# A change to a kernel

A Trainium2 kernel in Tile. Each change is traced through the code before it is run; then its result is given, and at the end why.

## The inputs

From the reference program:

~~~python
D_MODEL = 1024
BATCH = 1
SEQ = 1024
DEPTH = 1
ML_WIDTH = D_MODEL
ML_HEADS = 4
ML_HEAD_DIM = ML_WIDTH // ML_HEADS
ML_CHUNK = 128
CONV_WIDTH = 5
DA_WIDTH = D_MODEL
DA_HEADS = 8
DA_V_DIM = DA_WIDTH // DA_HEADS
DA_QK_DIM = DA_V_DIM // 2
Q_BLOCK = 128
ROPE_THETA = 10000.0
NORM_EPS = 1e-6
SEG_SIZES = (ML_WIDTH,) * 5 + (4 * ML_HEADS,) + (DA_WIDTH,) * 4 + (D_MODEL,) * 2
PROJ_WIDTH = sum(SEG_SIZES)
kernel_name = "hybrid_mlstm_diffattn_gated_block"
_drawn_inputs = setup_inputs
def setup_inputs(seed: int = 0) -> dict:
    key = jax.random.key(seed)
    ks = jax.random.split(key, 14)
    f32 = jnp.float32
    x = jax.random.normal(ks[0], (BATCH, SEQ, D_MODEL), f32)
    positions = (jnp.arange(SEQ, dtype=jnp.int32)[None, :]
                 + jax.random.randint(ks[1], (BATCH, 1), 0, 1024, dtype=jnp.int32))
    norm_g = 1.0 + 0.02 * jax.random.normal(ks[2], (DEPTH, D_MODEL), f32)
    w_in = jax.random.normal(ks[3], (DEPTH, D_MODEL, PROJ_WIDTH), f32) * D_MODEL ** -0.5
    zeros_h = jnp.zeros((ML_HEADS,), f32)
    f_off = jnp.linspace(3.0, 6.0, ML_HEADS, dtype=f32)
    gate_offsets = jnp.stack([zeros_h, f_off, zeros_h, f_off])
    ml_gate_b = 0.1 * jax.random.normal(ks[4], (DEPTH, 4, ML_HEADS), f32) + gate_offsets[None]
    ml_conv_w = jax.random.normal(ks[5], (DEPTH, CONV_WIDTH, 2 * ML_WIDTH), f32) * CONV_WIDTH ** -0.5
    ml_norm_g = 1.0 + 0.02 * jax.random.normal(ks[6], (DEPTH, ML_HEADS, ML_HEAD_DIM), f32)
    da_lambda = 0.1 * jax.random.normal(ks[7], (DEPTH, 4, DA_QK_DIM), f32)
    da_subln_g = 1.0 + 0.02 * jax.random.normal(ks[8], (DEPTH, DA_V_DIM), f32)
    gate_b = 0.02 * jax.random.normal(ks[9], (DEPTH, 2, D_MODEL), f32)
    w_branch_a = jax.random.normal(ks[10], (DEPTH, ML_WIDTH, D_MODEL), f32) * ML_WIDTH ** -0.5
    w_branch_b = jax.random.normal(ks[11], (DEPTH, DA_WIDTH, D_MODEL), f32) * DA_WIDTH ** -0.5
    w_out = jax.random.normal(ks[12], (DEPTH, D_MODEL, D_MODEL), f32) * D_MODEL ** -0.5
    final_g = 1.0 + 0.02 * jax.random.normal(ks[13], (D_MODEL,), f32)
    return {"x": x, "positions": positions, "norm_g": norm_g, "w_in": w_in,
            "ml_gate_b": ml_gate_b, "ml_conv_w": ml_conv_w, "ml_norm_g": ml_norm_g,
            "da_lambda": da_lambda, "da_subln_g": da_subln_g, "gate_b": gate_b,
            "w_branch_a": w_branch_a, "w_branch_b": w_branch_b, "w_out": w_out,
            "final_g": final_g}
def setup_inputs(seed=0):
    import zlib
    import numpy as np
    out = dict(_drawn_inputs(seed))
    spreads = {}
    factors = {'norm_g': 4.497, 'ml_norm_g': 8.0, 'da_subln_g': 8.0, 'gate_b': 8.0, 'final_g': 2.741}
    for name, (base, spread) in spreads.items():
        noise = np.random.default_rng([zlib.crc32(name.encode()), seed]).standard_normal(out[name].shape)
        drawn = base * np.exp(spread * noise) if base else spread * noise
        out[name] = __import__('jax').numpy.asarray(drawn.astype(out[name].dtype))
    for name, factor in factors.items():
        out[name] = (out[name] * factor).astype(out[name].dtype)
    return out
~~~

## The kernel

This version passes the check below. Parts that the changes do not touch are left out, as marked.

~~~python
import numpy as np
import concourse.bass as bass
import concourse.tile as tile
from concourse import mybir
from concourse.masks import make_identity
F32 = mybir.dt.float32
F32R = mybir.dt.float32r
I32 = mybir.dt.int32
AF = mybir.ActivationFunctionType
ALU = mybir.AluOpType
AX = mybir.AxisListType
S = 1024
D = 1024
EPS = 1e-6
NH_A, DH = 4, 256
NH_B = 8
L = 256
NC = S // L
NB = L // 128
LAMBDA_INIT = 0.8 - 0.6 * float(np.exp(-0.0))
OFF = dict(aq=0, ak=1024, av=2048, ao=3072, az=4096, ag=5120, bq=5136, bk=6160, bv=7184, bz=8208, ga=9232, gb=10256)
PI = float(np.pi)
def two_pi_parts():
    full = 2.0 * np.pi
    p1 = np.floor(full * 2.0 ** 9) / 2.0 ** 9
    p2 = np.floor((full - p1) * 2.0 ** 21) / 2.0 ** 21
    p3 = float(np.float32(full - p1 - p2))
    return float(p1), float(p2), p3
INF = 1.0e9
FILL = (2, 0, 0, 0, 0, 0, 0, 3, 3, 1, 1, 0, 1, 0)
MM = 0.214
TP = 0.109
LAG = dict(Th=2.5, Sh=1.7, PVh=4.9, Mh=8.3, Fh=4.5, qk=5.3, T=6.8, PV=3.9, M=0.3, F=1.4, TTh=2.0, TT=1.8, POh=1.0,
           PO=1.5, Wh=2.4, W=22.0, STh=2.1, ST=4.9, th=1.7, t=4.5, aq=1.4, outh=8.1, out=30.4, G=3.9)
class Unit:
    __slots__ = ("cost", "fn", "keys", "tag", "hold", "name", "after", "lane")
    def __init__(self, cost, fn, keys=(), tag=None, hold=0.0, name=None, after=(), lane=0):
        self.cost, self.fn, self.keys = cost, fn, keys
        self.tag, self.hold, self.name, self.after, self.lane = tag, hold, name, after, lane
def wide(t):
    return t.rearrange("p k e -> p (k e)").rearrange("p (k e) -> p k e", e=256)
class Weaver:
    def __init__(self):
        self.now, self.free, self.ends, self.banks, self.out, self.coming = 0.0, {}, {}, {}, [], set()
    def ready(self, u):
        t = 0.0
        for n, d in u.after:
            t = max(t, self.ends.get(n, INF if n in self.coming else 0.0) + d)
        if u.tag:
            held = sorted(self.free.get(u.tag, []))
            n = self.banks.get(u.tag, 1)
            if len(held) >= n:
                t = max(t, held[-n])
        return t
    def put(self, u):
        self.now = max(self.now, self.ready(u)) + u.cost
        if u.tag:
            self.free[u.tag] = (self.free.get(u.tag, []) + [self.now + u.hold])[-8:]
        if u.name:
            self.ends[u.name] = self.now
        self.out.append(u)
    def add(self, *units):
        for u in units:
            self.put(u)
    def weave(self, *lists):
        lanes = {}
        for i, un in enumerate(lists):
            total, c = sum(u.cost for u in un) or 1.0, 0.0
            for u in un:
                lanes.setdefault((i, u.lane), []).append((c / total, u))
                c += u.cost
        self.coming = {u.name for un in lists for u in un if u.name}
        heads = list(lanes.values())
        while heads:
            best = min(heads, key=lambda l: (max(self.ready(l[0][1]), self.now), l[0][0]))
            u = best.pop(0)[1]
            self.put(u)
            self.coming.discard(u.name)
            heads = [l for l in heads if l]
class Block:
    def __init__(self, tc, A):
        self.tc, self.nc, self.A = tc, tc.nc, A
        nc = self.nc
        self.v, self.a, self.p, self.t, self.q = nc.vector, nc.scalar, nc.gpsimd, nc.tensor, nc.sync
        self.wt = {}
        self.raws = {}
        for n in ("w1", "w2", "wy", "wr"):
            setattr(self, n, _Late(self, "_" + n))
        self.gc = {}
    def mm(self, out, pairs):
        n = len(pairs)
        for i, (l, r) in enumerate(pairs):
            self.t.matmul(out, lhsT=l, rhs=r, start=(i == 0), stop=(i == n - 1))
    def tr(self, out, in_):
        k = in_.shape[0]
        self.t.transpose(out, in_, self.ident[0:k, 0:k])
    def rsqrt(self, pool, ssq, scale, bias, name, bufs=1):
        shp = list(ssq.shape)
        t = lambda n: pool.tile(shp, F32, name=f"{name}_{n}", tag=f"rsq{n}{shp[1]}", bufs=bufs)
        val, y, w = t("v"), t("y"), t("w")
        if isinstance(bias, float):
            self.v.tensor_scalar(out=val, in0=ssq, scalar1=scale, scalar2=bias, op0=ALU.mult, op1=ALU.add)
        else:
            self.v.scalar_tensor_tensor(out=val, in0=ssq, scalar=scale, in1=bias, op0=ALU.mult, op1=ALU.add)
        self.p.tensor_tensor(out=y, in0=val, in1=self.mhalf[:, 0:shp[1]], op=ALU.pow)
        self.v.tensor_tensor(out=w, in0=y, in1=y, op=ALU.mult)
        self.v.tensor_tensor(out=w, in0=w, in1=val, op=ALU.mult)
        self.v.tensor_scalar(out=w, in0=w, scalar1=-0.5, scalar2=1.5, op0=ALU.mult, op1=ALU.add)
        self.v.tensor_tensor(out=y, in0=y, in1=w, op=ALU.mult)
        return y
    def col_src(self, key):
        kind = key[0]
        if kind == "w_in":
            return self.A["w_in"][0][:, key[1]:key[1] + 128]
        return self.A[kind][0][:, key[1]:key[1] + 128]
    def load_raw(self, key):
        if key in self.raws:
            return self.raws[key]
        raw = self.wpool.tile([128, 8, 128], F32, name="raw", tag="raw")
        if key[0] == "ag":
            src = self.A["w_in"][0][:, OFF["ag"]:OFF["ag"] + 16]
            self.q.dma_start(out=raw[:, :, 0:16], in_=src.rearrange("(k p) e -> p k e", p=128))
        elif key[0] in ("av", "bv"):
            o = OFF[key[0]] + 256 * key[1]
            src = self.A["w_in"][0][512 * key[2]:512 * key[2] + 512, o:o + 256]
            self.q.dma_start(out=wide(raw), in_=src.rearrange("(k p) e -> p k e", p=128))
        else:
            self.q.dma_start(out=raw, in_=self.col_src(key).rearrange("(k p) e -> p k e", p=128))
        self.raws[key] = raw
        return raw
    def load_w(self, key):
        if key in self.wt:
            return
        wH = self.wpool.tile([128, 8, 128], F32R, name="wH", tag="wH")
        wL = self.wpool.tile([128, 8, 128], F32R, name="wL", tag="wL")
        wHf = wH.bitcast(F32)
        if key[0] == "rope":
            _, h, half = key
            for i, seg in enumerate(("bq", "bk")):
                raw = self.load_raw(("w_in", OFF[seg] + h * 128))
                src = raw.rearrange("p k (j t i) -> p k j t i", j=2, t=2)[:, :, :, half, :]
                c = slice(64 * i, 64 * i + 64)
                vw = lambda x: x[:, :, c].rearrange("p k (j i) -> p k j i", j=2)
                self.a.copy(vw(wH), src)
                self.p.tensor_tensor(out=vw(wL), in0=src, in1=vw(wHf), op=ALU.subtract)
        elif key[0] == "ag":
            raw = self.load_raw(key)[:, :, 0:16]
            self.p.memset(wHf[:, :, 16:32], 0.0)
            self.a.copy(wH[:, :, 0:16], raw)
            self.p.tensor_tensor(out=wH[:, :, 32:48], in0=raw, in1=wHf[:, :, 0:16], op=ALU.subtract)
            del self.raws[key]
        else:
            raw = self.load_raw(key)
            self.a.copy(wH, raw)
            self.p.tensor_tensor(out=wL, in0=raw, in1=wHf, op=ALU.subtract)
            del self.raws[key]
        self.wt[key] = (wH, wL)
    def run(self, units):
        order = []
        for u in units:
            for k in u.keys:
                if k not in order:
                    order.append(k)
        last = {}
        for i, u in enumerate(units):
            for k in u.keys:
                last[k] = i
        nxt = 0
        for i, u in enumerate(units):
            if u.keys:
                need = max(order.index(k) for k in u.keys) + 1
                while nxt < len(order) and (nxt <= need or nxt == need + 1 and len(self.wt) < 3):
                    self.load_w(order[nxt])
                    nxt += 1
            u.fn()
            for k in u.keys:
                if last[k] == i:
                    del self.wt[k]
    PIECES = 8
    def proj(self, key, half, done, H=None, name=None):
        box = {}
        step = 24 // self.PIECES
        def piece(i):
            if i == 0:
                box["ps"] = self.psA.tile([128, 512], F32, name="pj", tag="pj", bufs=2)
            ps, (wH, wL) = box["ps"], self.wt[key]
            rows = H or (lambda k: (self.hH[half][:, k, :], self.hL[half][:, k, :]))
            for n in range(i * step, (i + 1) * step):
                k, m = n // 3, n % 3
                rH, rL = rows(k)
                l, r = ((wH, rH), (wH, rL), (wL, rH))[m]
                self.t.matmul(ps, lhsT=l[:, k, :], rhs=r, start=(n == 0), stop=(n == 23))
            if i == self.PIECES - 1:
                done(ps)
        un = [Unit(MM * step, lambda i=i: piece(i), (key,)) for i in range(self.PIECES)]
        un[-1].name = name
        return un
    def v_units(self, seg, n, done, after=()):
        box = {}
        def piece(s2, g):
            if g == 0:
                box["ps"] = self.psA.tile([128, 2, 256], F32, name="pj", tag="pj", bufs=2)
            ps = box["ps"]
            i, kh, k0 = g // 4, (g // 2) % 2, 2 * (g % 2)
            wH, wL = (wide(x) for x in self.wt[(seg, n, kh)])
            s = 2 * s2 + i
            c = slice((s % 4) * 128, (s % 4) * 128 + 128)
            for k in range(k0, k0 + 2):
                hH, hL = (x[s // 4][:, 4 * kh + k, c] for x in (self.hH, self.hL))
                for m, (l, r) in enumerate(((hH, wH), (hL, wH), (hH, wL))):
                    self.t.matmul(ps[:, i, :], lhsT=l, rhs=r[:, k, :], start=(kh == 0 and k == 0 and m == 0),
                                  stop=(kh == 1 and k == 3 and m == 2))
            if g == 7:
                done(s2, ps)
        return [Unit(6 * TP, lambda s2=s2, g=g: piece(s2, g), ((seg, n, (g // 2) % 2),), after=after)
                for s2 in range(4) for g in range(8)]
    def bank(self, tag, shape=(128, 512)):
        return self.psB.tile(list(shape), F32, name=tag, tag=tag, bufs=self.banks[tag])
    def load_small(self, pool):
        A, q, cp = self.A, self.a, self.const
        self.posi = pool.tile([8, 128], I32, name="posi")
        q.dma_start(out=self.posi, in_=A["positions"].rearrange("o (t c) -> (o t) c", c=128))
        self.inv = pool.tile([128, 32], F32, name="inv")
        q.dma_start(out=self.inv, in_=A["inv_freq"].broadcast_to([128, 32]))
        self.gin = pool.tile([8, 128], F32, name="gin")
        q.dma_start(out=self.gin, in_=A["norm_g"].rearrange("o (t c) -> (o t) c", c=128))
    def load_rest(self, pool):
        A, q, cp = self.A, self.q, self.const
        self.rows = rows = pool.tile([105, 128], F32, name="rows")
        q.dma_start(out=rows[0:16], in_=A["gate_b"].rearrange("o g (t c) -> (o g t) c", c=128))
        q.dma_start(out=rows[16:24], in_=A["ml_norm_g"].rearrange("o n (t c) -> (o n t) c", c=128))
        q.dma_start(out=rows[24:104], in_=A["ml_conv_w"].rearrange("o j (t c) -> (o j t) c", c=128))
        q.dma_start(out=rows[104:105], in_=A["da_subln_g"])
        self.lp = pool.tile([128, 4, 64], F32, name="lp")
        q.dma_start(out=self.lp, in_=A["da_lambda"].rearrange("o g c -> o (g c)").broadcast_to([128, 256])
                    .rearrange("p (g c) -> p g c", g=4))
        self.bias16 = cp.tile([16, 1], F32, name="bias16")
        q.dma_start(out=self.bias16, in_=A["ml_gate_b"].rearrange("o g (n u) -> (o g n) u", u=1))
    def norm_gain(self):
        ps = self.bank("T")
        self.tr(ps[:, 0:8], self.gin)
        self.g_in = self.const.tile([128, 8], F32, name="g_in")
        self.v.tensor_copy(self.g_in, ps[:, 0:8])
    def params(self):
        v, cp = self.v, self.const
        ps = self.bank("T")
        self.tr(ps[:, 0:105], self.rows)
        cols = cp.tile([128, 105], F32, name="cols")
        v.tensor_copy(cols, ps[:, 0:105])
        self.gbh = cp.tile([128, 16], F32, name="gbh")
        v.tensor_scalar(out=self.gbh, in0=cols[:, 0:16], scalar1=0.5, scalar2=None, op0=ALU.mult)
        self.mlg = cp.tile([128, 8], F32, name="mlg")
        v.tensor_scalar(out=self.mlg, in0=cols[:, 16:24], scalar1=0.25, scalar2=None, op0=ALU.mult)
        self.conv = cols[:, 24:104]
        self.subln = cols[:, 104:105]
    def load_x(self, pool, half):
        if half == 0:
            self.xs = []
        for i in range(4 * half, 4 * half + 4):
            t = pool.tile([128, D], F32, name=f"x{i}")
            self.q.dma_start(out=t, in_=self.A["x"][0][i * 128:(i + 1) * 128, :])
            self.xs.append(t)
    def norm_x(self, pool, i):
        x = self.xs[i]
        ssq = pool.tile([128, 1], F32, name="ssqx", bufs=2)
        sq = pool.tile([128, D], F32, name="sq", bufs=2)
        self.a.activation(out=sq, in_=x, func=AF.Square, accum_out=ssq)
        rs = self.rsqrt(pool, ssq, 1.0 / D, EPS, f"rs{i}", bufs=2)
        self.v.tensor_scalar(out=x, in0=x, scalar1=rs[:, 0:1], scalar2=None, op0=ALU.mult)
    def transpose_block(self, i):
        if i == 0:
            pj = [self.psA.tile([128, 512], F32, name="pj", tag="pj", bufs=2) for _ in range(2)]
            self.xps = pj + [self.bank("T") for _ in range(6)]
        for k in range(8):
            self.tr(self.xps[k][:, i * 128:(i + 1) * 128], self.xs[i][:, k * 128:(k + 1) * 128])
    def transpose_x(self, k):
        ps = self.bank("T")
        for i in range(4):
            self.tr(ps[:, i * 128:(i + 1) * 128], self.xs[4 + i][:, k * 128:(k + 1) * 128])
        self.split_h(1, k, ps)
    def split_h(self, half, k, ps):
        g = self.g_in[:, k:k + 1]
        self.a.mul(self.hH[half][:, k, :], ps, g)
        self.v.scalar_tensor_tensor(out=self.hL[half][:, k, :], in0=ps, scalar=g,
                                    in1=self.hH[half][:, k, :].bitcast(F32), op0=ALU.mult, op1=ALU.subtract)
    def lam(self, pool):
        v, a = self.v, self.a
        lp = self.lp
        pr = pool.tile([128, 2, 64], F32, name="pr")
        v.tensor_tensor(out=pr, in0=lp[:, 0::2, :], in1=lp[:, 1::2, :], op=ALU.mult)
        sm = pool.tile([128, 2], F32, name="sm")
        v.tensor_reduce(out=sm, in_=pr, axis=AX.X, op=ALU.add)
        v_e = pool.tile([128, 2], F32, name="v_e")
        a.activation(out=v_e, in_=sm, func=AF.Exp)
        self.nlam = self.const.tile([128, 1], F32, name="nlam")
        v.scalar_tensor_tensor(out=self.nlam, in0=v_e[:, 1:2], scalar=-LAMBDA_INIT, in1=v_e[:, 0:1],
                               op0=ALU.add, op1=ALU.subtract)
    def angles(self, pool):
        v, a = self.v, self.a
        posf = pool.tile([8, 128], F32, name="posf")
# ... lines 301 to 303 left out
        pos = pool.tile([128, 8], F32, name="pos")
        v.tensor_copy(pos, ps[:, 0:8])
        t3 = lambda n: pool.tile([128, 8, 32], F32, name=n)
# ... lines 307 to 327 left out
        scol = pool.tile([128, 1], F32, name="scol")
# ... lines 329 to 332 left out
        for src in (cs, sn):
            rep = pool.tile([128, 8, 4, 32], F32, name="rep", bufs=2)
            v.tensor_copy(rep, src.unsqueeze(2).broadcast_to([128, 8, 4, 32]))
            self.reps.append(rep)
    def tables(self, i, g):
        if g == 0:
            t = self.tab.tile([128, S], F32, name=("cosT", "sinT")[i])
            setattr(self, ("cosT", "sinT")[i], t)
        dst = getattr(self, ("cosT", "sinT")[i])
        ps = self.bank("T")
        for k in range(4):
            self.tr(ps[:, k * 128:(k + 1) * 128], self.reps[i][:, 4 * g + k].rearrange("p a b -> p (a b)"))
        self.v.tensor_scalar(out=dst[:, g * 512:(g + 1) * 512], in0=ps, scalar1=self.scol[:, 0:1], scalar2=None, op0=ALU.mult)
    def ml_gates(self):
        A, v, a, p, q = self.A, self.v, self.a, self.p, self.q
        cp, pool = self.const, self.w2
        X = {}
        def load():
            X["hm"] = hm = pool.tile([128, 8, DH], F32, name="hm", tag="hm", bufs=1)
            X["sm"] = sm = pool.tile([128, S], F32, name="gb0", tag="gb0", bufs=1)
            X["slots"] = [hm[0:64, i, 0:L] for i in range(8)]
            X["used"] = 0
        def small(w):
            X["used"] += w
            return X["sm"][0:64, X["used"] - w:X["used"]]
        def products(half, part):
            if part == 0:
                X["ps"] = self.psA.tile([128, 512], F32, name="pj", tag="pj", bufs=2)
            if half == 0 and part == 0:
                X["gts"] = self.wpool.tile([128, 8, 128], F32, name="gts", tag="raw").rearrange("p k e -> p (k e)")[0:16]
# ... lines 363 to 374 left out
        def rows():
            gd = self.dram.tile([16, S], F32, name="gd")
# ... lines 377 to 407 left out
            gg = self.dram.tile([2, 4 * NC, L], F32, name="gg")
# ... lines 409 to 454 left out
        def columns():
            for nm, src in X["out"].items():
# ... lines 457 to 459 left out
                dst = cp.tile([128, 4 * NC, NB, 2], F32, name="gc_" + nm)
# ... lines 461 to 466 left out
            self.dec = cp.tile([128, 2, 32], F32, name="dec128")
# ... lines 468 to 473 left out
    def gate_units(self, seg, i):
        key = ("w_in", OFF[seg] + 128 * i)
        idx = (0 if seg == "ga" else 8) + i
        def done(half, ps):
            t = self.wpool.tile([128, 512], F32, name="gt", tag="gt")
            self.a.activation(out=t, in_=ps, func=AF.Tanh, scale=0.5, bias=self.gbh[:, idx:idx + 1])
            self.q.dma_start(out=self.tg[seg][i][:, half * 512:(half + 1) * 512], in_=t)
        return sum((self.proj(key, half, lambda ps, half=half: done(half, ps)) for half in range(2)), [])
    def da_proj(self, h, st):
        A, v, a, p, q = self.A, self.v, self.a, self.p, self.q
# ... lines 484 to 486 left out
        def first(half, pa):
            c = slice(half * 512, (half + 1) * 512)
            m = [w1.tile([128, 512], F32, name=f"m{i}", tag=f"m{i}", bufs=1) for i in range(2)]
            st["m"] = m
            v.tensor_tensor(out=m[0], in0=pa, in1=self.cosT[:, c], op=ALU.mult)
            v.tensor_tensor(out=m[1], in0=pa, in1=self.sinT[:, c], op=ALU.mult)
        def second(half, pb):
            c = slice(half * 512, (half + 1) * 512)
            if half == 0:
                st["k"] = w1.tile([128, 2, S], F32R, name="kst", tag="kst", bufs=2)
            qH = w1.tile([128, 2, 512], F32R, name="qH", tag="qH", bufs=3)
            qL = w1.tile([128, 2, 512], F32R, name="qL", tag="qL", bufs=3)
            st["q", half] = (qH, qL)
            m = st["m"]
            hl = w1.tile([128, 4, 512], F32R, name="hl", tag="hl", bufs=1)
# ... lines 502 to 508 left out
            dr = self.dram.tile([4, 4, 32, 512], F32, name="stk", tag="stk", bufs=2)
# ... lines 510 to 517 left out
        def zz(half, ps):
            st["g", half] = g = w1.tile([128, 512], F32, name="zg", tag="zg", bufs=2)
            a.activation(out=g, in_=ps, func=AF.Tanh, scale=0.5)
            v.scalar_tensor_tensor(out=g, in0=g, scalar=1.0, in1=ps, op0=ALU.add, op1=ALU.mult)
# ... lines 522 to 526 left out
        for half in range(2):
            z[(half + 1) * self.PIECES - 1].after = ((("G", h - 1, half), LAG["G"]),)
        return qk, z
    def da_v(self, n, sts):
        a, v, w1 = self.a, self.v, self.w1
        def done(s2, ps):
            for i, st in enumerate(sts):
                if s2 == 0:
                    st["v"] = tuple(w1.tile([128, 8, 128], F32R, name=f"v{x}", tag=f"v{x}", bufs=3) for x in "HL")
                vH, vL = (x[:, 2 * s2:2 * s2 + 2, :] for x in st["v"])
                src = ps[:, :, 128 * i:128 * i + 128]
                a.copy(vH, src)
                v.tensor_tensor(out=vL, in0=src, in1=vH.bitcast(F32), op=ALU.subtract)
        return self.v_units("bv", n, done, ((("PV", 2 * n - 2, 3, 1), 0.0),))
    def da_parts(self, h, st):
        v, a, p, q, w1 = self.v, self.a, self.p, self.q, self.w1
        def scores(t, j):
            if t == 0 and j == 0:
                st["Z"] = w1.tile([128, 2, 8], F32, name="Z", tag="Z", bufs=2)
                st["ms"] = w1.tile([128, 8], F32, name="ms", tag="ms", bufs=2)
                st["att"] = w1.tile([128, S], F32, name="att", tag="att", bufs=1)
            qH, qL = st["q", t // 4]
            c = slice((t % 4) * 128, (t % 4) * 128 + 128)
            Z = st["Z"]
# ... lines 551 to 555 left out
            nm = w1.tile([128, 1], F32, name="nm", tag="nm", bufs=3)
            v.tensor_reduce(out=nm, in_=ps, axis=AX.X, op=ALU.max, negate=True)
            e = w1.tile([128, S], F32, name=f"e{j}", tag=f"e{j}", bufs=2 if j == 0 else 1)
            a.activation(out=e, in_=ps, func=AF.Exp, bias=nm[:, 0:1], accum_out=Z[:, j, t:t + 1])
            st["e", j] = e
            if j == 1:
                e0 = st["e", 0]
                r = w1.tile([128, 1], F32, name="r", tag="r", bufs=1)
# ... lines 564 to 567 left out
        def transposes(t, g):
            pt = st["p", t]
            s = slice((t % 2) * 128, (t % 2) * 128 + 128)
            if t % 2 == 0:
                st["pT", t // 2, g] = (w1.tile([128, 4, 256], F32R, name="pH", tag="pH", bufs=2),
                                       w1.tile([128, 4, 256], F32R, name="pL", tag="pL", bufs=2))
            pH, pL = st["pT", t // 2, g]
            ps = self.bank("T", (128, 4, 128))
            for i in range(4):
                self.tr(ps[:, i, :], pt[:, (4 * g + i) * 128:(4 * g + i + 1) * 128])
            a.copy(pH[:, :, s], ps)
            v.tensor_tensor(out=pL[:, :, s], in0=ps, in1=pH[:, :, s].bitcast(F32), op=ALU.subtract)
        def pv(t2, g):
            vH, vL = st["v"]
            if g == 0:
                st["pv"] = self.bank("PV")
            ps = st["pv"]
            pH, pL = st.pop(("pT", t2, g))
            for i in range(4):
                k = 4 * g + i
                for m, (l, r) in enumerate(((vH, pH), (vH, pL), (vL, pH))):
                    self.t.matmul(ps[:, 0:256], lhsT=l[:, k, :], rhs=r[:, i, :], start=(k == 0 and m == 0), stop=(k == 7 and m == 2))
            if g == 1:
                a.copy(st["att"][:, t2 * 256:(t2 + 1) * 256], ps[:, 0:256])
        def squares(t2):
# ... lines 593 to 600 left out
            if t2 == 3:
                zz = w1.tile([128, 8], F32, name="zz", tag="zz", bufs=1)
# ... lines 603 to 610 left out
        def finish():
            rs = st["rs"]
            ps = self.bank("PV")
            self.tr(ps[0:8, 0:128], rs)
            rb = w1.tile([128, 512], F32, name="rb", tag="rb", bufs=1)
            rows = rb[0:8, 0:128]
            a.copy(rows, ps[0:8, 0:128])
            st["rsd"] = dr = self.dram.tile([8, 128], F32, name="rsd", tag="rsd", bufs=2)
            q.dma_start(out=dr, in_=rows)
            st["rb"] = rb
            spread(0)
        def spread(half):
            src = st["rsd"][4 * half:4 * half + 4].rearrange("(o t) c -> o (t c)", o=1).broadcast_to([128, 512])
            q.dma_start(out=st["rb"], in_=src)
        def scale(half):
            g = st["g", half]
            v.scalar_tensor_tensor(out=g, in0=g, scalar=self.subln, in1=st["rb"], op0=ALU.mult, op1=ALU.mult)
            q.dma_start(out=self.yb[h][:, half * 512:(half + 1) * 512], in_=g)
            if half == 0:
                st["rb"] = w1.tile([128, 512], F32, name="rb", tag="rb", bufs=1)
                spread(1)
        return dict(
            S=lambda t, j: Unit(4 * MM, lambda: scores(t, j), tag="S", hold=LAG["Sh"], name=("S", h, t, j), after=((("qk", h), LAG["qk"]),)),
            T=lambda t, g: Unit(4 * TP, lambda: transposes(t, g), tag="T", hold=LAG["Th"], name=("T", h, t, g),
                                after=((("S", h, t, 1), LAG["T"]),)),
            PV=lambda t2, g: Unit(12 * TP, lambda: pv(t2, g), tag="PV" if g == 0 else None, hold=LAG["PVh"], name=("PV", h, t2, g),
                                  after=((("T", h, 2 * t2 + 1, g), LAG["PV"]),)),
            M=lambda t2: Unit(2 * TP, lambda: squares(t2), tag="PV", hold=LAG["Mh"], name=("M", h, t2),
                              after=((("PV", h, t2, 1), LAG["M"]), (("z", h if t2 == 3 else -1), 0.0))),
            G=lambda half: Unit(0.0, lambda: scale(half), name=("G", h, half)),
            F=lambda: Unit(TP, finish, tag="PV", hold=LAG["Fh"], after=((("M", h, 3), LAG["F"]),)))
    @staticmethod
    def da_cycle(cur, prev, t):
        before = cur if t > 0 else prev
        un = []
        if cur:
            un.append(cur["S"](t, 0))
        own = cur if t >= 4 else prev
        if own and t % 2 == 0:
            un.append(own["M"]((t // 2 - 2) % 4))
        if prev and t in (4, 5):
            un.append(prev["G"](t - 4))
        own = cur if t >= 3 else prev
        pair = ((t - 1) // 2 - 1) % 4
        if own and t % 2 == 1:
            un += [own["PV"](pair, 0), own["PV"](pair, 1)]
        if before:
            un.append(before["T"]((t - 1) % 8, 0))
        if cur:
            un.append(cur["S"](t, 1))
        if prev and t == 3:
            un.append(prev["F"]())
        if before:
            un.append(before["T"]((t - 1) % 8, 1))
        return un
    def ml_proj(self, n, st):
        v, a, p, q, w2 = self.v, self.a, self.p, self.q, self.w2
        def qk(seg, i, half, ps):
            if half == 0:
                raw = w2.tile([128, S + 4], F32, name="cin", tag="cin", bufs=1)
# ... lines 671 to 673 left out
                if i == 0:
                    st[seg] = tuple(w2.tile([128, 2, S], F32R, name=f"{seg}{x}", tag=f"{seg}{x}", bufs=1) for x in "HL")
# ... lines 676 to 680 left out
            if seg == "ak":
                acc = w2.tile([128, S], F32, name="acc", tag="acc", bufs=2)
                st["kf", i] = acc
            else:
                acc = w2.tile([128, 8, DH], F32, name="hm", tag="hm", bufs=1).rearrange("p a b -> p (a b)")[:, 0:S]
# ... lines 686 to 689 left out
            th = w2.tile([128, S], F32, name="th", tag="th", bufs=1)
# ... lines 691 to 695 left out
        def vv(s2, ps):
            if s2 == 0:
                st["v"] = tuple(w2.tile([128, 8, DH + 2], F32R, name=f"v{x}", tag=f"v{x}", bufs=1) for x in "HL")
                p.memset(st["v"][0][:, :, DH:DH + 2].bitcast(F32), 1.0)
                p.memset(st["v"][1][:, :, DH:DH + 2].bitcast(F32), 0.0)
            vH, vL = st["v"]
            o = lambda x: x[:, 2 * s2:2 * s2 + 2, 0:DH]
            a.copy(o(vH), ps)
            v.tensor_tensor(out=o(vL), in0=ps, in1=o(vH).bitcast(F32), op=ALU.subtract)
        def oo(i, half, ps):
            if half == 0:
                st["g", i] = w2.tile([128, S], F32, name="gA", tag="gA", bufs=2)
            a.activation(out=st["g", i][:, half * 512:(half + 1) * 512], in_=ps, func=AF.Tanh, scale=0.5)
        def zz(i, half, ps):
            g = st["g", i][:, half * 512:(half + 1) * 512]
            tz = self.wpool.tile([128, 512], F32, name="tz", tag="gt")
            a.activation(out=tz, in_=ps, func=AF.Tanh, scale=0.5)
            v.scalar_tensor_tensor(out=tz, in0=tz, scalar=1.0, in1=ps, op0=ALU.add, op1=ALU.mult)
            v.scalar_tensor_tensor(out=g, in0=g, scalar=1.0, in1=tz, op0=ALU.add, op1=ALU.mult)
# ... lines 715 to 727 left out
    def ml_core(self, n, st):
# ... lines 729 to 732 left out
        def prep():
            st["gb"] = []
            for d in range(2):
                t = w2.tile([128, S], F32, name=f"gb{d}", tag=f"gb{d}", bufs=1)
                q.dma_start(out=t, in_=self.gg[d, n * NC:(n + 1) * NC, :].rearrange("(o c) t -> o (c t)", o=1)
                            .broadcast_to([128, S]))
                st["gb"].append(t)
            st["ssq"] = w2.tile([128, 8], F32, name="ssq", tag="ssq", bufs=2)
        def weigh(c, d):
            kH = w2.tile([128, NB, DH], F32R, name="kwH", tag="kwH", bufs=1)
            kL = w2.tile([128, NB, DH], F32R, name="kwL", tag="kwL", bufs=1)
# ... lines 744 to 752 left out
            if both and d == 1:
                if c == NC - 2:
                    loc["kn"] = w2.tile([128, NC - 2, NB, DH], F32, name="kn", tag="th", bufs=1)
# ... lines 756 to 762 left out
        def state(c, d, i):
            vH, vL = st["v"]
            kH, kL = loc["kw"]
            to = c + 1 if d == 0 else c - 1
            prev = loc.get(("C", d, c))
            if i == 0:
                loc["C", d, to] = w2.tile([128, 2, DH + 2], F32, name=f"C{d}", tag=f"C{d}", bufs=2 if d == 0 else 3)
            C = loc["C", d, to]
# ... lines 771 to 776 left out
            self.mm(ps[:, 0:DH + 2], pairs)
            if prev is None:
                v.tensor_copy(C[:, i, :], ps[:, 0:DH + 2])
            else:
                v.scalar_tensor_tensor(out=C[:, i, :], in0=prev[:, i, :], scalar=self.dec[:, d, row(c):row(c) + 1],
                                       in1=ps[:, 0:DH + 2], op0=ALU.mult, op1=ALU.add)
        def split(c):
            for d in range(2):
                if (d, c) in ((0, 0), (1, NC - 1)):
                    continue
                C = loc["C", d, c]
                CH = w2.tile([128, 2, DH + 2], F32R, name=f"CH{d}", tag=f"CH{d}", bufs=1)
                CL = w2.tile([128, 2, DH + 2], F32R, name=f"CL{d}", tag=f"CL{d}", bufs=1)
                a.copy(CH, C)
                p.tensor_tensor(out=CL, in0=C, in1=CH.bitcast(F32), op=ALU.subtract)
                loc["CS", d] = (CH, CL)
        def t_tile(c, b):
            tt = c * NB + b
            if tt == 0:
                split(0)
                st["h"] = w2.tile([128, 8, DH], F32, name="hm", tag="hm", bufs=1)
# ... lines 798 to 808 left out
            for d in dirs:
                CH, CL = loc["CS", d]
# ... lines 811 to 814 left out
            den = w2.tile([128, 2], F32, name="den", tag="den", bufs=2)
            Ws = []
            for d in range(2):
                lo, hi = (0, (b + 1) * 128) if d == 0 else (b * 128, L)
                W = w2.tile([128, L], F32, name=f"W{d}", tag=f"W{d}", bufs=2)
# ... lines 820 to 823 left out
                sg = 1 if d == 0 else -1
                p.affine_select(out=dg, in_=dg, pattern=[[-sg, 128]], compare_op=ALU.is_ge, fill=0.0, base=0,
                                channel_multiplier=sg)
                v.scalar_tensor_tensor(out=W[:, lo:hi], in0=S_ps[:, lo:hi], scalar=1.0 / 64.0, in1=W[:, lo:hi],
# ... lines 828 to 830 left out
            t2 = lambda nm: w2.tile([128, 2], F32, name=nm, tag=nm, bufs=2)
# ... lines 832 to 857 left out
        def transposes(tt):
            Wc = loc.pop(("W", tt))
            pt = self.bank("T", (128, 4, 128))
            for i in range(NB):
                self.tr(pt[:, i, :], Wc[:, i * 128:(i + 1) * 128])
            WH = w2.tile([128, NB, 128], F32R, name="WH", tag="WH", bufs=2)
            WL = w2.tile([128, NB, 128], F32R, name="WL", tag="WL", bufs=2)
            a.copy(WH, pt[:, 0:NB])
            v.tensor_tensor(out=WL, in0=pt[:, 0:NB], in1=WH.bitcast(F32), op=ALU.subtract)
            loc["WT", tt] = (WH, WL)
        def pv(tt):
            vH, vL = st["v"]
            WH, WL = loc.pop(("WT", tt))
# ... lines 871 to 878 left out
            sq = w2.tile([128, DH], F32, name="sqh", tag="sqh", bufs=1)
# ... lines 880 to 884 left out
        def out(i, half):
            ps = self.bank("T")
            for k in range(4):
                self.tr(ps[:, k * 128:(k + 1) * 128], st["h"][:, 4 * half + k, i * 128:(i + 1) * 128])
            g = st["g", i]
            c = slice(half * 512, (half + 1) * 512)
            v.scalar_tensor_tensor(out=g[:, c], in0=ps, scalar=self.mlg[:, 2 * n + i:2 * n + i + 1], in1=g[:, c],
                                   op0=ALU.mult, op1=ALU.mult)
            if half == 1:
                q.dma_start(out=self.ya[2 * n + i], in_=g)
        TT = lambda t: Unit(2 * TP, lambda: transposes(t), tag="T", hold=LAG["TTh"], name=("TT", n, t), lane="P",
                            after=((("t", n, t), LAG["TT"]),))
        PO = lambda t: Unit(6 * TP, lambda: pv(t), tag="PO", hold=LAG["POh"], name=("PO", n, t), lane="P",
                            after=((("TT", n, t), LAG["PO"]),))
        def W_(c, d):
            kept = d == 0 and 0 < c < NC - 1
            return Unit(0.0 if kept else 4 * TP, lambda: weigh(c, d), tag=None if kept else "T", hold=LAG["Wh"],
                        name=("W", n, c, d), lane="W",
                        after=((("ak", n), LAG["W"]), (("t", n, c * NB - 1 if d == 0 else -1), 0.0)))
        ST = lambda c, d, i: Unit(6 * TP, lambda: state(c, d, i), tag="T", hold=LAG["STh"], lane="W",
# ... lines 905 to 910 left out
            un.append(Unit(18 * TP, lambda c=c, b=b: t_tile(c, b), tag="I", hold=LAG["th"], name=("t", n, tt), lane="t",
                           after=((("aq", n), LAG["aq"]), (("ST", n, c - 1, 0), LAG["t"]), (("ST", n, c + 1, 1), LAG["t"]),
                                  (("TT", n, tt - 2), 0.0), (("ST", n, c if b == NB - 1 else -1, 0), 0.0))))
# ... lines 914 to 919 left out
                un.append(PO(tt - 1))
            if fwd:
                un += [ST(c, 0, 0), ST(c, 0, 1)]
        tail = [TT(7), PO(7)]
        late = [Unit(4 * TP, lambda i=i, half=half: out(i, half), tag="T", hold=LAG["outh"], after=((("PO", n, 7), LAG["out"]),))
                for i in range(2) for half in range(2)]
        return un, tail, late
    def load_y(self, src, i, slot):
        raw = self.wy.tile([128, S], F32, name="yraw", tag="yraw", bufs=2)
        self.q.dma_start(out=raw, in_=src[i])
        h, l = slot("H"), slot("L")
        self.a.copy(h, raw)
        self.v.tensor_tensor(out=l, in0=raw, in1=h.bitcast(F32), op=ALU.subtract)
        return h, l
    def slot(self, which, dt=F32R):
        pool, bufs = {"yb": (self.wy, 16), "mb": (self.wy, 8), "r": (self.wr, 16)}[which]
        return pool.tile([128, S], dt, name="sl_" + which, tag=which, bufs=bufs)
    def mix_units(self, seg, st):
        v, a, p, q = self.v, self.a, self.p, self.q
        def start(i):
            t = self.wy.tile([128, S], F32, name="tgl", tag="tgl", bufs=2)
            q.dma_start(out=t, in_=self.tg[seg][i])
            st["tg"] = t
            if seg == "gb":
                st["m", i] = self.slot("mb", F32)
            else:
                w = "r" if i < 4 else "mb" if i < 7 else "yb"
                st["mix", i] = (self.slot(w), self.slot(w))
        def done(i, half, ps):
            c = slice(half * 512, (half + 1) * 512)
            t, m = st["tg"][:, c], st["m", i][:, c]
            if seg == "gb":
                v.scalar_tensor_tensor(out=m, in0=t, scalar=1.0, in1=ps, op0=ALU.add, op1=ALU.mult)
                return
            v.scalar_tensor_tensor(out=t, in0=t, scalar=1.0, in1=ps, op0=ALU.add, op1=ALU.mult)
            v.tensor_tensor(out=m, in0=m, in1=t, op=ALU.add)
            H, Lo = st["mix", i]
            a.mul(H[:, c], m, 0.5)
            v.scalar_tensor_tensor(out=Lo[:, c], in0=m, scalar=0.5, in1=H[:, c].bitcast(F32), op0=ALU.mult, op1=ALU.subtract)
        w = "w_branch_b" if seg == "gb" else "w_branch_a"
        un = []
        for i in range(8):
            un.append(Unit(0.0, lambda i=i: start(i)))
            for half in range(2):
                c = slice(half * 512, (half + 1) * 512)
                un += self.proj((w, 128 * i), half, lambda ps, i=i, half=half: done(i, half, ps),
                                lambda k, c=c: (st[seg, k][0][:, c], st[seg, k][1][:, c]))
        return un
    def load_wo(self, k, st, which):
        row = self.A["w_out"][0][k * 128:(k + 1) * 128, :]
        flat = lambda t: t.rearrange("p k e -> p (k e)")
        if which == "w":
            raw, h, l = (flat(self.wpool.tile([128, 8, 128], dt, name=f"wo{n}", tag=n))
                         for n, dt in (("raw", F32), ("wH", F32R), ("wL", F32R)))
        else:
            raw = self.wy.tile([128, D], F32, name="yraw", tag="yraw", bufs=2)
            h, l = self.slot(which), self.slot(which)
        self.q.dma_start(out=raw, in_=row)
        st["wo", k] = (h, l)
        for c in (slice(0, 512), slice(512, 1024)):
            self.a.copy(h[:, c], raw[:, c])
            self.v.tensor_tensor(out=l[:, c], in0=raw[:, c], in1=h[:, c].bitcast(F32), op=ALU.subtract)
    def out_units(self, st):
        v, a, p, q, A = self.v, self.a, self.p, self.q, self.A
        def begin():
            st["fg"] = self.slot("yb", F32)
            q.dma_start(out=st["fg"], in_=A["final_g"].rearrange("(o d) -> o d", o=1).broadcast_to([128, D]))
        def load(t):
            x = self.wy.tile([128, D], F32, name="xr", tag="tgl", bufs=2)
            q.dma_start(out=x, in_=A["x"][0][t * 128:(t + 1) * 128, :])
            st["x", t] = x
            st["ssq", t] = self.wy.tile([128, 3], F32, name="ssqo", tag="ssqo", bufs=2)
        cuts = lambda t: (0, 512, 1024) if t < 7 else (0, 512, 768, 1024)
        def piece(t, i, g):
            if i == 0 and g == 0 and t + 1 < 8:
                load(t + 1)
            s = slice(t * 128, (t + 1) * 128)
            ct = cuts(t)
            c, n = slice(ct[i], ct[i + 1]), len(ct) - 1
            if g == 0:
                st["ps"] = self.psA.tile([128, 512], F32, name="pj", tag="pj", bufs=2)
            ps = st["ps"][:, 0:ct[i + 1] - ct[i]]
            for k in range(2 * g, 2 * g + 2):
                (mH, mL), (h, l) = st["mix", k], st["wo", k]
                for m, (x, y) in enumerate(((mH, h), (mH, l), (mL, h))):
                    self.t.matmul(ps, lhsT=x[:, s], rhs=y[:, c], start=(k == 0 and m == 0), stop=(k == 7 and m == 2))
            if g < 3:
                return
            x, ssq = st["x", t], st["ssq", t]
            v.tensor_tensor(out=x[:, c], in0=ps, in1=x[:, c], op=ALU.add)
            sq = self.wy.tile([128, D], F32, name="sqo", tag="yraw", bufs=2)
            a.activation(out=sq[:, c], in_=x[:, c], func=AF.Square, accum_out=ssq[:, i:i + 1])
            fg = st["fg"]
            if i == 0:
                v.tensor_tensor(out=x[:, c], in0=x[:, c], in1=fg[:, c], op=ALU.mult)
            if i == n - 2:
                part = self.wy.tile([128, 1], F32, name="part", tag="part", bufs=2)
                v.tensor_reduce(out=part, in_=ssq[:, 0:n - 1], axis=AX.X, op=ALU.add)
                v.tensor_scalar(out=part, in0=part, scalar1=1.0 / D, scalar2=EPS, op0=ALU.mult, op1=ALU.add)
                st["part"] = part
            if i == n - 1:
                rs = self.rsqrt(self.wy, ssq[:, i:i + 1], 1.0 / D, st["part"], "ro")
                h = slice(512, 1024)
                a.mul(x[:, 0:512], x[:, 0:512], rs[:, 0:1])
                q.dma_start(out=A["out"][0][s, 0:512], in_=x[:, 0:512])
                v.scalar_tensor_tensor(out=x[:, h], in0=x[:, h], scalar=rs[:, 0:1], in1=fg[:, h], op0=ALU.mult, op1=ALU.mult)
                q.dma_start(out=A["out"][0][s, h], in_=x[:, h])
        un = [Unit(0.0, begin), Unit(0.0, lambda: load(0))]
        for t in range(8):
            for i in range(len(cuts(t)) - 1):
                un += [Unit(6 * MM, lambda t=t, i=i, g=g: piece(t, i, g)) for g in range(4)]
        return un
    def build(self):
        tc = self.tc
        opened = {}
        def enter(name, attr, **k):
            def f():
                cm = tc.tile_pool(name=name, bufs=1, reuse_waits="tile", **k)
                setattr(self, "_" + attr, cm.__enter__())
                setattr(self, attr, _Late(self, "_" + attr))
                opened[name] = cm
            setattr(self, attr, _Late(self, "_" + attr))
            return Unit(0.0, f)
        def banks(name, **b):
            e = enter(name, "psB", space=bass.MemoryType.PSUM)
            return Unit(0.0, lambda: (setattr(self, "banks", b), e.fn()))
        def leave(*names):
            return Unit(0.0, lambda: [opened.pop(name).__exit__(None, None, None) for name in names])
        do = lambda f, cost=0.0: Unit(cost, f)
        pool = lambda *x, **k: tc.tile_pool(*x, **k)
        with pool(name="const", bufs=1) as self.const, \
                pool(name="dram", bufs=1, space=bass.MemoryType.DRAM) as self.dram, \
                pool(name="psA", bufs=1, space=bass.MemoryType.PSUM) as self.psA, \
                pool(name="wts", bufs=1) as wp, \
                tc.manual_schedule(engines={mybir.EngineType.PE}):
            self.wpool = _Pool(wp, dict(raw=2, wH=3, wL=3, gt=1))
            dt = lambda n: [self.dram.tile([128, S], F32, name=f"{n}{i}") for i in range(8)]
            self.tg = {"ga": dt("tga"), "gb": dt("tgb")}
            self.ya, self.yb = dt("ya"), dt("yb")
            self.ident = self.const.tile([128, 128], F32, name="ident")
            make_identity(self.nc, self.ident)
            self.mhalf = self.const.tile([128, 8], F32, name="mhalf")
            self.v.memset(self.mhalf, -0.5)
            gq = [("gb", i) for i in range(8)] + [("ga", i) for i in range(8)]
            fill = lambda m: sum((self.gate_units(*gq.pop(0)) for _ in range(m)), [])
            def begin():
                self.hH = [self.hpool.tile([128, 8, 512], F32R, name=f"hH{i}") for i in range(2)]
                self.hL = [self.hpool.tile([128, 8, 512], F32R, name=f"hL{i}") for i in range(2)]
                keys = [g[0].keys[0] for g in (g0, g1)]
                self.load_x(self.p0, 0)
                self.load_small(self.p0)
                self.load_raw(keys[0])
                self.load_raw(keys[1])
                self.load_rest(self.p0)
                self.load_x(self.p0, 1)
                self.norm_gain()
                for i in range(4):
                    self.norm_x(self.p0, i)
                self.load_w(keys[0])
            sts = [dict() for _ in range(NH_B)]
            stm = [dict() for _ in range(NH_A)]
            st3 = {}
            w = Weaver()
            w.add(enter("h", "hpool", side="right"), enter("tab", "tab"), enter("p0", "p0"), banks("ps0", T=6), do(begin))
            k = self.PIECES
            g0, g1 = fill(1), fill(1)
            w.add(*[do(lambda i=i: self.transpose_block(i), 8 * TP) for i in range(4)])
            w.add(do(lambda: [self.split_h(0, k, self.xps[k]) for k in range(8)]))
            w.add(do(lambda: ([self.norm_x(self.p0, i) for i in range(4, 8)], self.params())))
            tx = [do(lambda k=k: self.transpose_x(k), 4 * TP) for k in range(8)]
            w.add(*g0[:k], *g1[:k], *tx)
            w.add(do(lambda: (self.angles(self.p0), self.lam(self.p0))), *g0[k:], *g1[k:])
            w.add(*[do(lambda i=i, g=g: self.tables(i, g), 4 * TP) for i in range(2) for g in range(2)])
            w.add(leave("ps0", "p0"), enter("w1", "w1"), banks("ps1", S=2, T=1, PV=1))
            w.banks.update(S=2)
            qk, z = zip(*[self.da_proj(h, sts[h]) for h in range(NH_B)])
            c = len(qk[0]) // 2
            w.add(*qk[0][:c], *z[0], *qk[0][c:], *self.da_v(0, sts[0:2]))
            prev = None
            for h in range(NH_B):
                cur = self.da_parts(h, sts[h])
                main = sum((self.da_cycle(cur, prev, t) for t in range(8)), [])
                ahead = qk[h + 1] if h + 1 < NH_B else []
                if h + 1 == NH_B:
                    nxt = fill(FILL[h]) + z[h]
                elif h % 2 == 1:
                    nxt = ahead + self.da_v((h + 1) // 2, sts[h + 1:h + 3]) + fill(FILL[h])
                else:
                    nxt = z[h - 1] + ahead + fill(FILL[h]) + z[h] if h else ahead + fill(FILL[0])
                w.weave(main, nxt)
                prev = cur
            w.weave(sum((self.da_cycle(None, prev, t) for t in range(6)), []), fill(2))
            w.add(leave("ps1", "w1", "tab"))
            w.add(enter("w2", "w2"), banks("ps2", T=2, SS=1, PO=1, I=1))
            w.banks.update(T=2)
            gl, gmm, late = self.ml_gates()
            w.add(*gl, *fill(FILL[9]), *gmm)
            for n in range(NH_A):
                pr, oz = self.ml_proj(n, stm[n])
                core, tail, out = self.ml_core(n, stm[n])
                cut = len(pr) * 2 // 3
                w.weave(late, pr[:cut])
                w.add(*pr[cut:])
                w.weave(core, oz + fill(FILL[10 + n]))
                late = tail + out
            rest = fill(len(gq))
            cut = len(rest) // 4
            w.weave(late, rest[:cut])
            w.add(leave("ps2", "w2"), enter("wy", "wy"))
            yb = lambda x: self.slot("yb")
            loads = [do(lambda k=k: st3.__setitem__(("gb", k), self.load_y(self.yb, k, yb)), 1.0) for k in range(8)]
            w.weave(loads, rest[cut:])
            w.add(leave("h"), enter("wr", "wr", side="right"))
            passB = self.mix_units("gb", st3)
            r = lambda x: self.slot("r")
            loads = [do(lambda k=k: st3.__setitem__(("ga", k), self.load_y(self.ya, k, r)), 1.0) for k in range(4)]
            w.add(*passB[:len(passB) // 2])
            w.weave(loads, passB[len(passB) // 2:])
            w.add(*[do(lambda k=k: st3.__setitem__(("ga", k), self.load_y(self.ya, k, yb))) for k in range(4, 8)])
            passA = self.mix_units("ga", st3)
            loads = [do(lambda k=k: self.load_wo(k, st3, "yb"), 1.0) for k in range(3)]
            k = len(passA) // 2
            w.add(*passA[:k])
            w.weave(loads, passA[k:2 * k - 2 * self.PIECES])
            w.add(*[do(lambda k=k: self.load_wo(k, st3, "w")) for k in (3, 4)])
            w.add(*passA[2 * k - 2 * self.PIECES:])
            w.add(*[do(lambda k=k: self.load_wo(k, st3, "r")) for k in (5, 6, 7)])
            w.add(*self.out_units(st3))
            w.add(leave("wr"), leave("wy"))
            units = w.out
            self.run(units)
class _Pool:
    def __init__(self, pool, bufs):
        self.pool, self.bufs = pool, bufs
    def tile(self, shape, dt, name=None, tag=None):
        return self.pool.tile(shape, dt, name=name, tag=tag, bufs=self.bufs[tag])
class _Late:
    def __init__(self, owner, attr):
        self.owner, self.attr = owner, attr
    def tile(self, *x, **k):
        return getattr(self.owner, self.attr).tile(*x, **k)
_INS = ["x", "positions", "norm_g", "w_in", "ml_gate_b", "ml_conv_w", "ml_norm_g", "da_lambda", "da_subln_g", "gate_b",
        "w_branch_a", "w_branch_b", "w_out", "final_g"]
def kernel(**inputs):
    import concourse.bacc as _bacc
    from concourse.bass_utils import run_bass_kernel_spmd as _run
    nc = _bacc.Bacc("TRN2", target_bir_lowering=False, num_devices=1, dynamic_dma_scratch_size=1024)
    arrays, args = {}, {}
    def add(name, a):
        arrays[f"in_{name}_dram"] = a
        args[name] = nc.dram_tensor(f"in_{name}_dram", a.shape, mybir.dt.from_np(a.dtype), kind="ExternalInput").ap()
    for name in _INS:
        add(name, np.ascontiguousarray(inputs[name]))
    add("inv_freq", (10000.0 ** (-np.arange(0, 64, 2).astype(np.float64) / 64)).astype(np.float32).reshape(1, 32))
    args["out"] = nc.dram_tensor("out_dram", (1, S, D), F32, kind="ExternalOutput").ap()
    with tile.TileContext(nc) as tc:
        Block(tc, args).build()
    r = _run(nc, [arrays], core_ids=[0])
    return r.results[0]["out_dram"]
~~~

## The check

Each version is built for the chip and then run in the instruction-level simulator with its race detector on. The run must end, and the outputs must be finite and agree with the reference within bounds. A version can fail by a data race, a semaphore race, a deadlock, NaN or inf, wrong values, a read of memory that it has not written, or a refusal by the build. The simulator fills memory that was never written with NaN and refuses most reads of bytes that still belong to an earlier tile. Tile gives a tile its slot at its first write; tiles of one tag take their slots in the order in which the code first writes them, while other ready work may be reordered; a deadlock over slots is found when the kernel is built. The race detector takes semaphore waits and drains, with what follows from them, as order. Queue order serves between TensorE's matmuls and transposes, except in the row-tile case below; on another engine it does not order a compute instruction's write after an earlier compute instruction's read, whatever the distance. It also counts as data races, when nothing orders them, two engines on one PSUM bank and 32-partition quadrant, reads included; two matmuls from different row tiles of one tiling mode into one bank and quadrant; and two Pool instructions in which different Q7 cores both read or both write the same 16 partitions, the cores being counted from each operand's start partition. A wait on an engine's compute instruction covers its earlier compute instructions. Most reads of SBUF or PSUM bytes last written under another tensor's name are refused, padding included.

## Change 1, to the kernel above

~~~diff
--- before.py
+++ after.py
@@ -27,7 +27,7 @@
     p3 = float(np.float32(full - p1 - p2))
     return float(p1), float(p2), p3
 INF = 1.0e9
-FILL = (2, 0, 0, 0, 0, 0, 0, 3, 3, 1, 1, 0, 1, 0)
+FILL = (2, 0, 0, 0, 0, 0, 0, 3, 3, 0, 1, 0, 1, 0)
 MM = 0.214
 TP = 0.109
 LAG = dict(Th=2.5, Sh=1.7, PVh=4.9, Mh=8.3, Fh=4.5, qk=5.3, T=6.8, PV=3.9, M=0.3, F=1.4, TTh=2.0, TT=1.8, POh=1.0,
@@ -1108,7 +1108,10 @@
                     nxt = z[h - 1] + ahead + fill(FILL[h]) + z[h] if h else ahead + fill(FILL[0])
                 w.weave(main, nxt)
                 prev = cur
-            w.weave(sum((self.da_cycle(None, prev, t) for t in range(6)), []), fill(2))
+            end = sum((self.da_cycle(None, prev, t) for t in range(6)), [])
+            w.weave(end[:-3], fill(FILL[8]))
+            g0, k = fill(1), self.PIECES // 2
+            w.add(*g0[:k], end[-3], *g0[k:2 * k], end[-2], *g0[2 * k:3 * k], end[-1], *g0[3 * k:])
             w.add(leave("ps1", "w1", "tab"))
             w.add(enter("w2", "w2"), banks("ps2", T=2, SS=1, PO=1, I=1))
             w.banks.update(T=2)
~~~

### Trace

1. Hunk by hunk.
   - `FILL[9]` goes 1 → 0, so no gate projection stands between `gl` and `gmm`.
   - The drain after the head loop weaves `end[:-3]` with `fill(FILL[8])` (3 gates, was 2). It then adds one more gate, 16 units, with the last three `end` units at cuts 4, 8, 12.
   - That hunk also assigns `g0` and `k` inside `build`. Tags touched include `pj`, `raw`, `wH`, `wL`, `gt`, `PV`, `rb`.

2. Is every gate still made once? Before: 1+1, `FILL[0..7]`=5, 2, 1, 2 = 12, and `fill(len(gq))` makes 4. After: 7, 3, 1, 0, 2 = 13, rest 3. All 16 are popped once, which closes the count.

3. What are the three tail units?
   - `da_cycle(None, prev, t)` gives t=0: M(2), T(7,0), T(7,1); t=1: PV(3,0), PV(3,1); t=2: M(3); t=3: F; t=4: G(0); t=5: G(1).
   - So `end[-3:]` is F, G(0), G(1). F follows M(3), and G(0) follows F, which writes `rb`.
   - `g0[:4]`, `g0[4:8]`, `g0[8:12]`, `g0[12:]` cover 16 units. Nothing is lost, and all precede `leave("ps1", "w1", "tab")`.

4. Who else reads the rebound names?
   - Later uses of `k` are lambda defaults, comprehension variables, or follow `k = len(passA) // 2`. The early slices `g0[:k]` are evaluated before the rebinding. `k` closes.
   - `g0` does not close so quickly: `begin` has `keys = [g[0].keys[0] for g in (g0, g1)]`, a closure read. `do(begin)` only makes a Unit, and its `fn` is called in `self.run(units)`, the last statement of `build`. By then `g0` is the second list.

5. Which key is that? Pops 0–1 are the first `g0`, `g1`; 2–3 come from `FILL[0]`; 4–6 from `FILL[7]`; 7–9 from `FILL[8]`. The new `g0` is pop 10, namely `("ga", 2)`. So `begin` runs `load_raw` and `load_w` for `("w_in", OFF["ga"]+256)`. Values stay right, because `load_w` returns early when the key is in `self.wt`, and gb0 is loaded later by `run`. What is lost is a slot: `wt[ga2]` is deleted only after its last unit, in the drain after head 7.

6. Does one resident pair out of `wH=3, wL=3` fit at the start?
   - The first gb0 unit has need=1 and loads gb0 and gb1: ga2, gb0, gb1 = 3.
   - The first gb1 unit has need=2 and loads rope(0,0), a fourth tile, since `nxt <= need` has no limit.
   - That write can wait: gb0 and gb1 finish on TensorE before any rope matmul, so their slots return. No cycle here.

7. Head 0: `w.add(*qk[0][:c], *z[0], *qk[0][c:], ...)`. The body joining `first` and `second` is left out. However, `first` overwrites `st["m"]` and `second` reads it, so the order must be first(0), second(0), first(1), second(1).
   - Each is a projection of 8 pieces, so 32 units and c=16. The two keys are rope(0,0) and rope(0,1), as `load_w` takes `half` from the key.
   - Both keys are used in units 0–15 and again in 16–31. `z[0]`, with its own bz key, stands between.

8. Do four tiles have to be live at once?
   - While z[0] multiplies, rope(0,0) and rope(0,1) still have later readers, bz is needed now, and ga2 has readers after head 7. That makes 4 tiles for 3 slots. The passing version holds exactly 3.
   - `self.a.copy(wH, raw)` for bz is its first write and needs a slot. Tiles of one tag are first written in order, and ga2, rope(0,0), rope(0,1) came earlier.

9. Could the scheduler pull the rope readers forward? `tc.manual_schedule(engines={mybir.EngineType.PE})` keeps TensorE in written order, so `qk[0][c:]` stays behind z[0]. The cycle is: z[0] matmul → bz `wH` copy → slot release → second-half rope matmul (or ga2 matmul) → behind z[0] on TensorE. `wL` has the same cycle. Not closed; it is a real slot deadlock.

10. Remaining places. In `da_v`, kh=0 and kh=1 alternate; with ga2 that makes 3, and the next key can wait. For `raw` (2 slots), ga2's raw is freed by its copy and subtract, and gb1's by `load_w(gb1)`; no cycle appears there. The drain gates write `tg` tiles in DRAM with their own names, and `gt` tiles come from `wpool`, still open.

11. Forecast: the only fault found is the late-bound `g0`, which pins one `wH`/`wL` slot from the start and leaves head 0 needing four. It does not depend on timing, and the build should find it as a slot deadlock before any value is computed. The residual doubt is the left-out unit order of `da_proj`, which `st["m"]` fixes well.

Verdict before the run: it deadlocks (chance of passing: 4 in 100).

### Result

The version deadlocked.

~~~text
DeadlockException: Deadlock detected!
Tile wH_637 (needed by I-641, InstTensorCopy from kernel.py::154) is waiting for a slot of tag 'wH' (without tag= or offset=, a tile's tag is its name) of pool 'wts' (bufs=3); all of that tag's slots are held by wH_214, wH_372, wH_602.
Tile raw_829 (needed by I-830, InstDMACopy from kernel.py::126) is waiting for a slot of tag 'raw' (without tag= or offset=, a tile's tag is its name) of pool 'wts' (bufs=2); all of that tag's slots are held by raw_639, raw_692.
If the tiles on a line above must be live at the same time, raise bufs= for their tag or give some of them another tag.
  line 1178, in kernel: with tile.TileContext(nc) as tc:
~~~

## Trying a fix

Steps 4 to 9 found it: `begin` reads the rebound `g0`, so ("ga", 2) keeps one `wH` slot. The three holders, likely `wH_214` for ga2 and `wH_372`, `wH_602` for the rope keys, leave `wH_637` none; `raw_829` queues behind its unread raws. A separate name for the late gate frees it.

~~~diff
--- before.py
+++ after.py
@@ -1111,6 +1111,6 @@
             end = sum((self.da_cycle(None, prev, t) for t in range(6)), [])
             w.weave(end[:-3], fill(FILL[8]))
-            g0, k = fill(1), self.PIECES // 2
-            w.add(*g0[:k], end[-3], *g0[k:2 * k], end[-2], *g0[2 * k:3 * k], end[-1], *g0[3 * k:])
+            gt, k = fill(1), self.PIECES // 2
+            w.add(*gt[:k], end[-3], *gt[k:2 * k], end[-2], *gt[2 * k:3 * k], end[-1], *gt[3 * k:])
             w.add(leave("ps1", "w1", "tab"))
             w.add(enter("w2", "w2"), banks("ps2", T=2, SS=1, PO=1, I=1))
~~~

With `gt` as the name, `begin` again loads gb0 and gb1, and the start matches the passing version. `gt` is no other local of `build`. What remains is new order in the drain: F, G(0), G(1) keep their sequence, each gate needs one `wH` and one `gt` slot, and 16 gates are still made. The first deadlock could have hidden a fault there or in the shorter stretch between `gl` and `gmm`; neither shows a cycle. Chance of passing: 91 in 100.

The patched version passed the check.

The run confirms that the new name ends the deadlock and that nothing it hid fails the check; the patched version was not run on a chip. It cures the fault and gives up nothing: the three gates, the late one and `FILL[9]` = 0 stay. `begin` still reads `g0` and `g1` late, so fixing its keys beforehand would be sturdier.

## Why change 1 failed

Python looks up a closure's name when the closure runs, and here every unit function runs in `self.run(units)`, after `build` has made its last assignment. The slot count in `_Pool`, together with the written order that `tc.manual_schedule` keeps on TensorE, turns one pinned pair into a stop, because the matmuls that would release a slot stand behind the one that needs the new tile. Before the change `g0` was assigned once, so `begin` loaded the key that the first gate uses and releases, and head 0 had all three slots.

On a chip. The build stops while the instructions are being ordered, so no program exists and nothing reaches a chip.

The trace in hindsight. The forecast was right. Step 4 decided it by separating the harmless rebinding of `k` from the closure read of `g0`; step 5 fixed the key, and steps 8 and 9 built the four-against-three cycle. The message confirms the slot count and supports step 6, since it lists no wait from the gb0 and gb1 stage. Step 7 inferred the unit order of `da_proj` from left-out lines through `st["m"]`, and the ids fit it. Step 10 found no separate `raw` cycle, and the patched version, with its `raw` count unchanged, passed. It also keeps the rebinding of `k`, which bears out that part of step 4.

To carry over. When a change assigns a name inside a function whose closures run later, find every closure that reads that name and recompute what it does with the last value. Where it loads a tile, count how long that tile stays live against the slots of its tag.
